# A change to a kernel

A Trainium2 kernel in raw Bass. Each change is traced through the code before it is run; then its result is given, and at the end why.

## The inputs

From the reference program:

~~~python
D_MODEL = 2048
BATCH = 1
SEQ = 256
DEPTH = 1
N_META = 16
SB_HEADS = 8
SB_HEAD_DIM = D_MODEL // 16
SB_WIDTH = SB_HEADS * SB_HEAD_DIM
POOL_WINDOWS = (2, 4, 8, 16)
POOL_GROUPS = len(POOL_WINDOWS)
POOL_WIDTH = D_MODEL // 2
POOL_GROUP_DIM = POOL_WIDTH // POOL_GROUPS
Q_BLOCK = 128
RMS_EPS = 1e-6
IN_SIZES = (SB_WIDTH, SB_WIDTH, SB_WIDTH, SB_WIDTH, POOL_WIDTH, POOL_WIDTH, D_MODEL, D_MODEL)
IN_COLS = sum(IN_SIZES)
CHUNK = 64
RET_HEADS = 8
RET_DK = D_MODEL // 16
RET_DV = D_MODEL // RET_HEADS
GDN_HEADS = 16
GDN_DK = D_MODEL // GDN_HEADS
GDN_DV = D_MODEL // GDN_HEADS
CONV_K = 4
XATTN_HEADS = 4
XATTN_DH = D_MODEL // XATTN_HEADS
MEM_TOKENS = 256
D_FF = 4 * D_MODEL
ROPE_THETA = 10000.0
NORM_EPS = 1e-6
GDN_QKV = 2 * GDN_HEADS * GDN_DK + GDN_HEADS * GDN_DV
IN_SPLITS = (RET_HEADS * RET_DK, RET_HEADS * RET_DK, RET_HEADS * RET_DV, RET_HEADS * RET_DV,
             GDN_QKV, GDN_HEADS, GDN_HEADS, GDN_HEADS * GDN_DV, D_MODEL, D_MODEL)
def setup_inputs(seed=0):
    out = dict(first_inputs(seed))
    for name, value in second_inputs(seed + 1).items():
        if name != "x":
            out[name + "_2"] = value
    return out
def setup_inputs(seed=0):
    import zlib
    import numpy as np
    out = dict(_drawn_inputs(seed))
    spreads = {}
    factors = {'norm_gain': 4.155,
     'norm_mix_g_2': 3.348,
     'ret_gn_g_2': 8.0,
     'gdn_norm_g_2': 8.0,
     'norm_x_g_2': 8.0,
     'norm_mem_g_2': 8.0,
     'norm_ffn_g_2': 13.912,
     'norm_final_g_2': 7.729}
    for name, (base, spread) in spreads.items():
        noise = np.random.default_rng([zlib.crc32(name.encode()), seed]).standard_normal(out[name].shape)
        drawn = base * np.exp(spread * noise) if base else spread * noise
        out[name] = jnp.asarray(drawn.astype(out[name].dtype))
    for name, factor in factors.items():
        out[name] = (out[name] * factor).astype(out[name].dtype)
    return out
~~~

## The kernel

This version passes the check below. Parts that the changes do not touch are left out, as marked.

~~~python
import numpy as np
import concourse.bass as bass
from concourse import mybir
ALU = mybir.AluOpType
ACT = mybir.ActivationFunctionType
F32 = mybir.dt.float32
F32R = mybir.dt.float32r
I32 = mybir.dt.int32
P = P_ = 128
D = 2048
NT = 16
T = 256
# ... lines 13 to 16 left out
def pairs():
    out = []
    def add(tag, i, src, c0, nu=2, r0=0, kt=8, nc=256):
        out.append((tag, i, src, r0, c0, nu, kt, nc))
# ... lines 21 to 44 left out
    for h in range(8):
# ... lines 46 to 48 left out
        if h % 2 == 0:
            add("gz", h // 2, "w_in_2", 12320 + 512 * (h // 2), nu=4, kt=4, nc=512)
# ... lines 51 to 86 left out
CON = {}
for _name, _n in (("ident", 128), ("ones", 128), ("nones", 128), ("ntri", 128), ("upto", 128), ("beyond", 128),
                  ("strict", 64), ("room", 128), ("eye", 64), ("below", 64), ("m2", 32), ("m4", 32), ("m8", 32),
                  ("m16", 32), ("m32", 32), ("invf", 1), ("eps6", 1), ("eps5", 1), ("eps12", 1), ("sgn", 1), ("mhalf", 4)):
    CON[_name] = (sum(n for _, n in CON.values()), _n)
NCON = sum(n for _, n in CON.values())
def constants():
# ... lines 94 to 97 left out
    tab = {
        "ident": p == f, "ones": np.ones((P, P)), "nones": -np.ones((P, P)), "ntri": -1.0 * (p >= f),
        "upto": p <= f, "beyond": p > f, "strict": g < r, "below": -1.0 * ((g == r) | ((r % 2 == 1) & (g == r - 1))),
        "eye": p % 64 == f[:, 0:64], "room": np.zeros((P, P)), "mhalf": np.full((P, 4), -0.5), "sgn": np.where(np.arange(P) < 64, -1.0, 1.0)[:, None],
# ... lines 102 to 108 left out
    for name, v in tab.items():
        o, n = CON[name]
# ... lines 111 to 132 left out
    def free(self, p, name, value):
        self.held.discard(p)
        self.freed[p] = (name, value)
class Plan:
    def __init__(self):
        self.steps, self.at, self.n = [], {}, {}
    def up(self, name, by=1):
        self.n[name] = self.n.get(name, 0) + by
        return self.n[name]
    def add(self, stage, key, **values):
        self.steps.append((stage, key))
        self.at[stage, key] = values
        return values
RAW, SPL = 3, 3
COLS = [(0, 256, 0), (256, 400, 112), (400, 416, 240)]
def make_plan():
    P = Plan()
    up, add, at = P.up, P.add, P.at
# ... lines 151 to 153 left out
    P.units, P.pairs = units, []
# ... lines 155 to 188 left out
        bank, freed = main.take()
# ... lines 190 to 223 left out
    def pair(kind, tag, ready, evac, half=False, lazy=False, hooks={}, defer=False, ahead=False, late=False, handed=None, lagged=False):
        p = begin(kind, tag, ready)
        full = done["unit"] + p["nu"]
        def read():
            name, value = evac(tag, p["idx"], p["bank"], full)
            main.free(p["bank"], name, value)
        for k in range(p["nu"]):
            end = k == p["nu"] - 1
            unit(half, hooks, lazy and end, read_late if k == 0 else None, (lambda: waiting.append(read)) if end and defer else read if end else None, ahead, late, k == handed, lagged and k == 0)
    def turns(kind, two, ready, half=False, hooks={}):
        ps = [(begin(kind, tag, ready), evac) for tag, evac in two]
        full = done["unit"] + 3
        def read(n):
# ... lines 237 to 241 left out
        for k in range(4):
            unit(half, hooks, first=read_late if k == 0 else None, last=read(k - 2) if k > 1 else None)
    def evac(stage, idx, b, full, by="ev", **more):
        s = 0 if stage in ("u", "k", "v", "gab", "res", "rv", "rg", "gta", "gz", "gtb") else up("sum")
        return add(stage, idx, b=b, full=full, sum=s, ev=up(by), **more)
# ... lines 247 to 267 left out
        t, idx, src, _, c0, nu, kt, nc = order[pi]
# ... lines 269 to 296 left out
    P.sum0 = up("nrm_vec")
# ... lines 298 to 404 left out
    P.pu_end = done["unit"]
# ... lines 406 to 429 left out
    P.layer1 = P.n["a_lo"]
# ... lines 431 to 445 left out
    P.xlast = {}
# ... lines 447 to 471 left out
    def early(stage, res, last, keys):
        def f():
            for k in keys:
                add(stage, k, used=last, res=res, hi=up("a_hi"), lo=up("a_lo"))
# ... lines 476 to 493 left out
    def second_half(stage, res, keys, then=None):
        keys, used = list(keys), done["unit"]
        def f(part):
            def g():
                for k in keys[part::2]:
                    add(stage, k, used=used, **res, hi=up("a_hi"), lo=up("a_lo"))
# ... lines 500 to 502 left out
        return {(used, 1): f(0), (used + 1, 0): f(1)}
# ... lines 504 to 509 left out
        P.mixed = up("nrm_vec")
# ... lines 511 to 517 left out
        P.mix_ready = r["r"]
        yield
        finish("tok", "token")
        P.tok_ready = at["fin", "tok"]["r"]
        yield
        finish("n1")
        for _ in range(3):
# ... lines 525 to 532 left out
    P.xn = {}
# ... lines 534 to 540 left out
        for _ in range(4):
# ... lines 542 to 584 left out
    def g_ret(h):
# ... lines 586 to 595 left out
        r = add("rav", h, b=(b0, b1), bf=(f0, f1), full=up("ret_pe"), v=up("ret_vec", 8), a=up("ret_act", 2))
# ... lines 597 to 601 left out
        normed.add(h)
        yield
    normed = set()
    def g_rtr(h):
        while h not in normed:
# ... lines 607 to 611 left out
        for e in range(2):
            b, bf = side.take()
            r = add("rtr", (h, e), b=b, bf=bf, full=up("ret_pe"), m=up("ret_m", 2))
            side.free(b, "ret_m", r["m"])
# ... lines 616 to 624 left out
        pair("N", "gta", phase3, ev_token_gate("gta", g_rtr))
    def ev_gab(tag, j, bs, full):
        t, tf = tmp.take()
        r = evac("gab", j, bs, full, t=t, tf=tf)
        tmp.held.add(t)
# ... lines 630 to 636 stand in the diff
                add("begin_gdn", 0)
            r = evac("conv", (h, n), bs, full)
            tasks.append(g_conv(n, h))
            return emptied(r)
        return f
    def g_conv(n, h):
        r = add("cv0", (h, n), v=up("cnv_vec", 4), cf=P.cacc)
# ... lines 644 to 646 left out
        r = add("cv1", (h, n), v=up("cnv_vec", 4))
        t, tf = tmp.take()
        tmp.held.add(t)
        r = add("cvs", (h, n), t=t, tf=tf, a=up("cnv_act"))
        if n == 2:
            tasks.append(g_gdn(h))
            yield
            r = add("cvv", h, t=t, z=up("cnv_vec"))
            tmp.free(t, "cnv_vec", r["z"])
            P.cacc = ("cnv_vec", r["z"])
            P.at["got", ("v", h)] = ("cnv_vec", r["z"])
            return
# ... lines 659 to 672 stand in the diff
        P.at["got", ("qk"[n], h)] = ("cnv_vec", r["y"])
    gates, ended = set(), set()
    def gate_done(h):
        gates.add(h)
        return iter(())
    ev_gz_all, ev_gtb_all = ev_token_gate("gz", None), ev_token_gate("gtb", gate_done)
# ... lines 679 to 760 left out
    def memn(keys, used):
        for k in keys:
            add("memn", k, used=used, hi=up("a_hi"), lo=up("a_lo"))
    for h in range(8):
# ... lines 765 to 767 left out
        if h % 2 == 0:
            pair("N", "gz", phase3, ev_gz, half=True, ahead=h > 0, lagged=h > 0)
# ... lines 770 to 824 left out
    def g_x(h):
# ... lines 826 to 840 left out
        if h == 3:
            for j in (6, 7):
                add("a6", j, used=P.xq_end, hi=up("a_hi"), lo=up("a_lo"))
# ... lines 844 to 847 left out
    P.xq_end = done["unit"]
    for j in range(4, 6):
        add("a6", j, used=P.xq_end, hi=up("a_hi"), lo=up("a_lo"))
# ... lines 851 to 855 left out
    P.xo_end = done["unit"]
# ... lines 857 to 859 left out
    P.b_end = None
# ... lines 861 to 898 left out
        P.b_end = done["unit"]
    last, u = begin("N", "f2", phase_b), done["unit"]
    P.split = (u, u + 1)
# ... lines 902 to 938 left out
def program(nc, A):
    P = make_plan()
    at, units = P.at, P.units
    sems = {}
    def S(name):
        if name not in sems:
            sems[name] = nc.alloc_semaphore("s_" + name)
        return sems[name]
# ... lines 947 to 949 left out
    def place(off, shape, dt=F32, name=None):
        made[0] += 1
        return nc.alloc_sbuf_tensor_at(name or f"t{made[0]}", shape, dt, offset=off)
    class Arena:
        def __init__(self, off):
            self.off = off
        def get(self, shape, dt=F32, name=None):
# ... lines 957 to 962 left out
            return place(o, shape, dt, name)
# ... lines 964 to 975 left out
    con_off = ar.off
    con = ar.get([P_, NCON], F32, "con")
    vec = ar.get([P_, NVEC], F32, "vec")
    tmps, tmps_r = [], []
    for i in range(4):
        o = ar.off
        tmps.append(ar.get([P_, 512], F32, f"tmp{i}"))
        tmps_r.append(place(o, [P_, 512], F32R))
# ... lines 984 to 995 left out
    vst = place(Macc_end, [P_, 2 * L + 112], name="vst")
# ... lines 997 to 1035 left out
    rs1 = place(st_at, [P_, T], name="rs1_")
    acc = {"n1": place(yn_at, [P_, 512], name="nacc1_"), "n2": place(yn_at + 2048, [P_, 512], name="nacc2_")}
# ... lines 1038 to 1044 left out
    rs2_at = CON["nones"][0]
# ... lines 1046 to 1048 left out
    kpos, vpos = [], []
# ... lines 1050 to 1052 left out
    cst = block(kpos, "cst", (P_, 2, T + 3))
    cacc = block(kpos, "cacc", (P_, 2, T))
    qkv = [block(kpos, "qkv" + x) for x in "qkv"]
    dM, dE, dC = block(kpos, "dM"), block(kpos, "dE"), block(kpos, "dC")
    names = ("cross", "vb", "Mf", "qkt", "Mn", "TT")
    set0 = [block(vpos, n + "_0") for n in names]
    gz = [block(vpos, "gz_0", (P_, 512))]
# ... lines 1060 to 1069 left out
    Mc = [x[:, 0:2, :].rearrange("p a (b c) -> p (a b) c", c=64) for x in Mn]
    Td = Tn[:, 0:2, :]
    T0 = Tn[:, 2:4, :].rearrange("p a (b c) -> p (a b) c", c=64)
    ob = ar.get([P_, 2, T], name="ob")
    gz.append(ar.get([P_, 512], name="gz_1"))
    osum = ar.get([P_, 4], name="osum")
    ors = ar.get([P_, 4], name="ors")
    mrow = ar.get([P_, T], name="mrow")
    cacc_r = place(kpos[1], [P_, 512], F32R, name="cacc_r")
    ones_r = place(con_off + 4 * CON["room"][0], [P_, P_], F32R, name="ones_r")
    mblk = [place(kpos[n], [P_, 512], name=f"mblk{n}") for n in (0, 1, 5, 6, 3, 4, 2, 7)]
    kpc = mblk
    vpc = [place(o, [P_, 2, 256], name=f"vpc{n}") for n, o in enumerate(vpos)]
    ar = Arena(rest_at)
    ar.get([P_, 1024])
    acc["n3"] = acc["n4"] = ar.get([P_, 512], name="nacc3_")
    rs = ar.get([P_, T], name="rs")
    rb = rs[:, :].unsqueeze(1).broadcast_to([P_, 2, T])
# ... lines 1088 to 1094 left out
    Mx = place(boff, [P_, NT, T], name="Mx")
    XT = place(kpos[0], [P_, 2, D], name="XT")
# ... lines 1097 to 1103 left out
    bank = {i: nc.alloc_psum_tensor(f"bank{i}", [P_, 512], F32) for i in range(2, 6)}
    def C(name):
        o, n = CON[name]
        return con[:, o:o + n]
# ... lines 1108 to 1128 left out
    def bc(name):
        return C(name).unsqueeze(1).broadcast_to([P_, 4, CON[name][1]])
# ... lines 1131 to 1168 left out
    RET_END = P.n["ret_m"]
    gdn_end = at["g_tr", 7]["m"]
    def tensor_program(q):
        asked = {}
        steady = [False]
        def free(f):
            if f:
                q.wait_ge(S(f[0]), f[1])
        def ones_sum(r, src, n):
            q.matmul(bank[r["b"]][:, 0:n], C("ones"), src, start=True, stop=True, skip_group_check=True).then_inc(S("nrm_pe"), 1)
        def mm_group(out, lhsT, rhs, start=True, stop=True):
            return q.matmul(out, lhsT, rhs, start=start, stop=stop, skip_group_check=True)
        def transpose(out, in_, ident=None):
            return q.transpose(out, in_, C("ident") if ident is None else ident)
# ... lines 1183 to 1192 left out
        def mm(key):
# ... lines 1194 to 1209 left out
            for i in range(kt) if split else range(half * kt // 2, (half + 1) * kt // 2):
# ... lines 1211 to 1220 left out
                for m in (half,) if split else range(1 if kind == "G" else 2):
                    cs = slice(m * 128, (m + 1) * 128)
                    if kind == "W":
                        o, hh, hl = (leap(x, 4, 4) for x in (out[:, m * 512:m * 512 + L], both[:, 0, :], both[:, 1, :]))
                        mm_group(o, wh[:, i, cs], hh, start=first, stop=False)
                        mm_group(o, wh[:, i, cs], hl, start=False, stop=False)
                        ins = mm_group(o, wl[:, i, cs], hh, start=False, stop=last)
                    elif kind == "N":
# ... lines 1229 to 1231 left out
                        mm_group(o, hh[:, cs], h_, start=first, stop=False)
                        mm_group(o, hh[:, cs], l_, start=False, stop=False)
                        ins = mm_group(o, hl[:, cs], h_, start=False, stop=last)
                    else:
                        n, c = (nc_, slice(0, nc_)) if kind == "G" else (128, cs)
                        o, h = out[0:n, m * 512:m * 512 + 2 * T], out[0:n, m * 512:m * 512 + T]
                        if pr["tag"] in META_TAGS:
                            mm_group(o, wh[:, i, c], both, start=first, stop=False)
                            ins = mm_group(leap(h, 4, 4), wl[:, i, c], leap(hh, 4, 4), start=False, stop=last)
                        else:
                            mm_group(leap(o, 4, 8), wh[:, i, c], leap(flat(both), 4, 8), start=first, stop=False)
                            step = 8 if leads(j) else 4
                            ins = mm_group(leap(h, step, 4), wl[:, i, c], leap(hh, step, 4), start=False, stop=last)
# ... lines 1245 to 1253 left out
        def s_mix(g, r):
# ... lines 1255 to 1257 left out
            for m in range(2):
                for k in range(2):
                    ins = mm_group(bank[r["b"]][:, m * T:(m + 1) * T], poolw[:, 2 * g + k, m * 128:(m + 1) * 128],
# ... lines 1261 to 1270 left out
        def s_att_z(h, r):
# ... lines 1272 to 1274 left out
            for k, (lo, hi, c) in enumerate(COLS):
                ins = mm_group(bank[r["b"]][:, lo:hi], kT[:, h * L + k * 128:h * L + (k + 1) * 128], qT[:, h, c:T], start=k == 0, stop=k == 2)
            ins.then_inc(S("att_pe"), 1)
        def s_att_e(h, r):
            q.wait_ge(S("att_pool"), at["att_z", h]["spc"])
            sp = spb[h % 3]
            for k, (lo, hi, c) in enumerate(COLS):
                for k2 in range(k, 3):
                    lo2, hi2, c2_ = COLS[k2]
                    ins = mm_group(bank[r["b"]][:, lo + c2_ - c:hi], C("ntri") if k2 == k else C("nones"), sp[:, lo2:hi2],
                                   start=False, stop=k2 == 2)
            ins.then_inc(S("att_pe"), 1)
        def s_att_o(h, r):
# ... lines 1288 to 1290 left out
            for k, (lo, hi, c) in enumerate(COLS):
                ins = mm_group(bank[r["b"]][:, c:T], v[:, k, h * 128:(h + 1) * 128], ab[h % 2][:, lo:hi], start=k == 0, stop=k == 2)
            ins.then_inc(S("att_pe"), 1)
        def s_fin(name, r):
# ... lines 1295 to 1298 left out
            else:
                src = TOKEN[name][1]
                q.wait_ge(S("nrm_vec"), P.mixed if name == "tok" else at["fold", src]["s"])
                for k in range(2):
                    ins = mm_group(bank[r["b"]][:, k:k + 1], acc[src][:, k * 128:(k + 1) * 128], C("ones")[:, 0:1])
# ... lines 1304 to 1308 left out
        def s_gab1(_, r):
            free(r["bf"])
            q.wait_ge(S("ev"), at["gab", 0]["ev"])
            for k in range(2):
                ins = transpose(bank[r["b"]][:, 32 * k:32 * (k + 1)], tmps[r["t"]][0:32, k * 128:(k + 1) * 128], C("ident")[0:32, 0:32])
            ins.then_inc(S("gab_pe"), 1)
        def s_gab2(_, r):
            free(r["bf"])
            q.wait_ge(S("gab_vec"), at["gab1", 0]["v"])
            for k in range(2):
                mm_group(bank[r["b"]][:, k * 16:(k + 1) * 16], C("upto"), la[:, k, :])
            ins = mm_group(bank[r["b"]][:, 32:48], C("beyond"), la[:, 0, :])
            ins.then_inc(S("gab_pe"), 1)
        def s_rsc(key, r):
# ... lines 1323 to 1325 left out
            mm_group(bank[r["b"]][:, 0:256], rr[1][:, e, 0:128], rr[0][:, e, :])
            mm_group(bank[r["b"]][:, 256:384], rr[1][:, e, 128:256], rr[0][:, e, 128:256]).then_inc(S("ret_pe"), 1)
        def s_rav(h, r):
# ... lines 1329 to 1333 left out
            for e in range(2):
                b, cs = bank[r["b"][e]], slice(e * 256, (e + 1) * 256)
                mm_group(b[:, 0:256], ST[:, e, 0:128], V_[:, 0, cs])
                mm_group(b[:, 256:512], ST[:, e, 128:256], V_[:, 0, cs], start=True, stop=False)
                ins = mm_group(b[:, 256:512], ST[:, e, 256:384], V_[:, 1, cs], start=False, stop=True)
            ins.then_inc(S("ret_pe"), 1)
        def s_rtr(key, r):
            h, e = key
            free(r["bf"])
            q.wait_ge(S("ret_vec"), at["rgt", h]["v"])
            for d in range(2):
                for n in range(2):
                    ins = transpose(bank[r["b"]][:, d * T + n * 128:d * T + (n + 1) * 128], yn[:, 2 * e + n, d * 128:(d + 1) * 128])
            ins.then_inc(S("ret_pe"), 1)
        def s_cvn(key, r):
            free(r["bf"])
            q.wait_ge(S("ones_r"), 1)
            q.wait_ge(S("cnv_act"), at["cvq", key]["a"])
            mm_group(bank[r["b"]][:, :], ones_r[:, :], cacc_r[:, :], start=True, stop=False)
            q.wait_ge(S("cnv_vec"), at["cvl", key]["lo"])
            mm_group(bank[r["b"]][:, :], ones_r[:, :], tmps_r[r["t"]][:, :], start=False, stop=True).then_inc(S("cnv_pe"), 1)
        def got(what, h):
            name, value = at["got", (what, h)]
            q.wait_ge(S(name), value)
        def s_g_dec(h, r):
            hd = [2 * h, 2 * h, 2 * h + 1, 2 * h + 1]
            k_ = qkv[1]
            free(r["f1"])
            q.wait_ge(S("gab_vec"), at["gab1", 0]["v"])
            for k in range(4):
                ins = mm_group(bank[r["b1"]][:, k * 128:(k + 1) * 128], la[:, k % 2, hd[k]:hd[k] + 1].broadcast_to([P_, 128]), C("upto"))
# ... lines 1365 to 1367 left out
            for k in range(4):
                ins = mm_group(bank[r["b2"]][:, k * 128:(k + 1) * 128], k_[:, k, :], k_[:, k, :])
            ins.then_inc(S("gdn_pe"), 1)
        def s_g_mat(h, r):
            free(r["f3"])
            got("q", h)
            for k in range(4):
                ins = mm_group(bank[r["b3"]][:, k * 128:(k + 1) * 128], qkv[1][:, k, :], qkv[0][:, k, :])
            ins.then_inc(S("gdn_pe"), 1)
        def s_g_x(h, r):
            free(r["bf"])
            for n, x in ((0, qkv[1]), (1, qkv[0])):
                for g in range(2):
                    ins = mm_group(bank[r["b"]][:, (2 * n + g) * 128:(2 * n + g + 1) * 128], qkv[1][:, 2 * g, :], x[:, 2 * g + 1, :])
            ins.then_inc(S("gdn_pe"), 1)
        def s_g_up(key, r):
# ... lines 1384 to 1386 left out
            for g in range(2):
                ins = mm_group(by_block(bank[r["b1"]][:, g * 128:(g + 1) * 128], d), Mc[h % 2][:, 2 * g:2 * g + 2, :],
                               odd(f2(TT_[h % 2])[:, g * 256:(g + 1) * 256], d))
            ins.then_inc(S("gdn_pe"), 1)
        def s_g_down(key, r):
# ... lines 1392 to 1395 left out
            for g in range(2):
                ins = mm_group(bank[r["b2"]][:, g * 128:(g + 1) * 128], Td[:, g, :], Cm[:, g, :])
# ... lines 1398 to 1404 left out
        def s_g_up64(h, r):
# ... lines 1406 to 1408 left out
            for g in range(2):
                two_tiles = slice(2 * g, 2 * g + 2)
                ins = mm_group(bank[r["b1"]][:, g * 128:(g + 1) * 128].rearrange("p (t c) -> p t c", t=2), f2(Mf[s])[:, g * 256:g * 256 + 128], TT_[s][:, two_tiles, LATE])
            ins.then_inc(S("gdn_pe"), 1)
        def s_g_down64(h, r):
            free(r["f2"])
            q.wait_ge(S("gdn_vec"), r["c"])
            for g in range(2):
                ins = mm_group(bank[r["b2"]][:, g * 128:(g + 1) * 128], Td[:, g, :], Ce[:, g, :])
            ins.then_inc(S("gdn_pe"), 1)
        def s_g_v(key, r):
# ... lines 1420 to 1423 left out
            for g in range(2):
                ins = mm_group(bank[r["b"]][:, g * 128:(g + 1) * 128], TT_[h % 2][:, 2 * g + t_, :], vb[h % 2][:, 2 * g + t_, :])
            ins.then_inc(S("gdn_pe"), 1)
        def s_g_o(key, r):
# ... lines 1428 to 1431 left out
            if not t_:
                for g in range(2):
                    mm_group(b[:, 256 + g * 128:256 + (g + 1) * 128], cross[s][:, g, :], U[:, g, :])
            for g in range(2):
                o = b[:, g * 128:(g + 1) * 128]
                if t_:
                    mm_group(o, cross[s][:, 2 + g, :], U[:, g, :], start=True, stop=False)
                ins = mm_group(o, qkt[s][:, 2 * g + t_, :], U[:, 2 * t_ + g, :], start=not t_, stop=True)
# ... lines 1440 to 1451 left out
        def s_x_s(h, r):
# ... lines 1453 to 1455 left out
            for n in range(2):
                for k in range(4):
                    ins = mm_group(bank[r["b"]][:, n * T:(n + 1) * T], qx[h % 2][:, k, n * 128:(n + 1) * 128],
# ... lines 1459 to 1467 left out
        def s_x_o(key, r):
# ... lines 1469 to 1472 left out
            for e in range(2):
                k = 2 * d + e
                for mt in range(2):
                    ins = mm_group(bank[r["b"]][:, e * T:(e + 1) * T], vpc[2 * h + k // 2][:, mt, (k % 2) * 128:(k % 2 + 1) * 128],
# ... lines 1477 to 1485 left out
        own = {"xt": s_xt, "r0s": s_r0s, "mix": s_mix, "vtr": s_vtr, "att_z": s_att_z, "att_e": s_att_e, "att_o": s_att_o, "fin": s_fin,
               "mixf": s_mixf, "gab1": s_gab1, "gab2": s_gab2, "rsc": s_rsc, "rav": s_rav, "rtr": s_rtr,
               "cvn": s_cvn, "g_dec": s_g_dec, "g_mat": s_g_mat, "g_up": s_g_up, "g_down": s_g_down,
# ... lines 1489 to 1491 left out
        for _ in range(6):
            mm_group(bank[2][:, 0:256], tmps[0][:, 0:128], tmps[0][:, 0:256])
        for stage, key in P.steps:
# ... lines 1495 to 1500 left out
    def scalar_program(q):
        def free(f):
            if f:
                q.wait_ge(S(f[0]), f[1])
        def s_hi(key, r):
# ... lines 1506 to 1510 left out
            q.activation(hi_of(j)[:, c], raw[j % RAW][:, c], ACT.Copy).then_inc(S("w_hi"), 1)
        def s_hi0(key, r):
# ... lines 1513 to 1515 left out
            q.activation(hi_of(j)[:, c], raw[j][:, c], ACT.Copy).then_inc(S("w_hi" if n % 2 else "first_hi"), 1)
        def s_load_vec(_, r):
            q.dma_start(vec[:, 16:NVEC], A["vec"][:, 16:NVEC]).then_inc(S("ld_vec"), 16)
        def s_ucopy(_, r):
            q.wait_ge(S("w_used"), r["full"])
            for m in range(2):
                ins = q.activation(ub[m][:, :], double[r["b"]][:, m * 512:m * 512 + L], ACT.Copy)
            ins.then_inc(S("ucopy"), 1)
        def s_a1(k, r):
# ... lines 1525 to 1530 left out
            q.activation(AL[:, k, 0, :], hs[:, k, :], ACT.Copy, scale=V("norm_gain", k)).then_inc(S("a_hi"), 1)
# ... lines 1532 to 1540 left out
        def s_r0(_, r):
            q.wait_ge(S("nrm_pe"), r["full"])
            rsqrt(r0[:, :], bank[r["b"]][:, 0:L], 1.0 / D, C("eps6"), "nrm_act", r["a"])
# ... lines 1544 to 1547 left out
        def b_hi(i, r):
            q.activation(BB[:, 2 * i:2 * i + 2, 0, :], two(tmps[r["t"]][:, :]), ACT.Copy).then_inc(S("b_hi"), 1)
# ... lines 1550 to 1581 left out
        def s_a2(k, r):
            q.wait_ge(S("w_used"), P.h_end)
            q.wait_ge(S("merged"), at["au", k]["m"])
            q.activation(A2(0, k), Macc[:, 2 * k:2 * k + 2, :], ACT.Copy).then_inc(S("a_hi"), 1)
# ... lines 1586 to 1610 left out
        def s_fin(name, r):
            q.preload_act_table_set("natural_log_exp_and_others")
            q.wait_ge(S("nrm_pe"), r["full"])
            if r["by"] == "row":
                if name == "n4":
                    q.wait_ge(S("ev"), at["xq", 7]["ev"])
                rsqrt(ROW[name][:, :], bank[r["b"]][:, 0:T], 1.0 / D, C("eps6"), "nrm_act", r["a"])
            else:
                eps = C("eps6") if name == "mem" else C("eps12")
                rsqrt(TOKEN[name][0][:, :], bank[r["b"]][:, 0:2], 1.0 / D, eps, "nrm_act", r["a"])
        def s_mixf(_, r):
            q.preload_act_table_set("natural_log_exp_and_others")
            q.wait_ge(S("nrm_pe"), r["full"])
            rsqrt(rs2, bank[r["b"]][:, 0:T], 1.0 / D, C("eps12"), "nrm_act", r["a"])
        def gained(stage, scale):
            def f(k, r):
                if stage == "a3":
                    q.wait_ge(S("nrm_vec"), at["begin2", 0]["g12"])
                q.wait_ge(S("w_used"), r["used"])
                q.wait_ge(S("ev"), at["res", (r["res"], k // 2)]["ev"])
                q.activation(AT[:, k, 0, :], X[:, k, :], ACT.Copy, scale=scale(k)).then_inc(S("a_hi"), 1)
            return f
        def s_trig(n, r):
            if n:
                q.wait_ge(S("trig_vec"), r["v"])
                if n == 1:
                    q.activation(sinb[:, :], ang[:, :], ACT.Sin, scale=C("sgn")).then_inc(S("trig_act"), 1)
# ... lines 1638 to 1649 left out
        def s_gab2(_, r):
            q.wait_ge(S("gab_pe"), r["full"])
            b = bank[r["b"]]
            q.activation(cum[:, :, :], b[:, 0:32].rearrange("p (t c) -> p t c", t=2), ACT.Copy).then_inc(S("gab_act"), 1)
            q.activation(rest[:, :], b[:, 32:48], ACT.Copy).then_inc(S("gab_act"), 1)
        def token_sigmoid(gate):
            def f(h, r):
                for m in range(2):
                    t = tmps[r["t"][m]][:, :]
                    if gate:
                        free(r["tf"][m])
                    q.wait_ge(S("ev"), r["ev"])
                    q.activation(t, gate(h, m) if gate else t, ACT.Sigmoid).then_inc(S("sig"), 1)
            return f
        def s_rtr(key, r):
            h, e = key
            q.wait_ge(S("ret_pe"), r["full"])
            for d in range(2):
                k = 4 * h + 2 * e + d
                q.activation(Macc2[:, k, :], bank[r["b"]][:, d * T:(d + 1) * T], ACT.Copy, scale=V("ret_gn_g_2", k)).then_inc(S("ret_m"), 1)
        def s_rav(h, r):
            q.preload_act_table_set("natural_log_exp_and_others")
            q.wait_ge(S("ret_vec"), r["v"])
            rsqrt(rsd[:, :], mv[:, :, 1], 1.0, C("eps5"), "ret_act", r["a"])
        def s_begin_gdn(_, r):
            q.wait_ge(S("ret_m"), RET_END)
            q.activation(ones_r[:, :], C("ones"), ACT.Copy).then_inc(S("ones_r"), 1)
        def s_cvs(key, r):
            q.preload_act_table_set("sigmoid_and_others")
            free(r["tf"])
            q.wait_ge(S("cnv_vec"), at["cv1", key]["v"])
            q.activation(tmps[r["t"]][:, :], f2(cacc), ACT.Sigmoid).then_inc(S("cnv_act"), 1)
        def s_cvq(key, r):
            q.wait_ge(S("cnv_vec"), r["z"])
# ... lines 1684 to 1689 stand in the diff
            q.wait_ge(S("cnv_pe"), r["full"])
            rsqrt(tmps[r["t"]][:, :], bank[r["b"]][:, :], 1.0, C("eps6"), "cnv_act", r["a"])
        def s_g_dec(h, r):
            if not h:
                q.wait_ge(S("gab_act"), at["gab2", 0]["a"])
            q.preload_act_table_set("natural_log_exp_and_others")
# ... lines 1696 to 1700 left out
        def s_g_inv0(h, r):
            q.wait_ge(S("gdn_vec"), r["n"])
            for n, x in enumerate(HALF):
                for t, y in enumerate(HALF):
                    q.activation(Td[y, :, x], T0[x, t:4:2, :], ACT.Copy).then_inc(S("gdn_act"), 1)
        def s_g_down(key, r):
            h, d = key
            q.wait_ge(S("gdn_pe"), r["p2"])
            for n, x in enumerate(HALF):
                for_x = bh(r["b2"])[x, :, n * 32:(n + 1) * 32].rearrange("p k (b e) -> p k b e", e=d)
                q.activation(odds(TT_[h % 2][x, :, x], d), for_x, ACT.Copy).then_inc(S("gdn_act"), 1)
# ... lines 1712 to 1720 left out
        def s_memn(k, r):
            q.wait_ge(S(f"mb{k // 2}"), 16)
            q.wait_ge(S("w_used"), r["used"])
            q.activation(AT[:, k, 0, :], mblk[k // 2][:, k % 2 * T:(k % 2 + 1) * T], ACT.Copy,
                         scale=V("norm_mem_g_2", k)).then_inc(S("a_hi"), 1)
        def s_mv(j, r):
# ... lines 1727 to 1732 left out
            for n in range(2):
                for m in range(2):
                    o = m * 512 + n * 256
                    q.activation(vpc[2 * j + n][:, m, :], d[:, o:o + 256], ACT.Copy, scale=fmem[:, m:m + 1]).then_inc(S("eva"), 1)
        def s_a4(j, r):
            q.wait_ge(S("gdn_m"), gdn_end)
            q.wait_ge(S("w_used"), r["used"])
            q.activation(A2(0, j), Macc2[:, 2 * j:2 * j + 2, :], ACT.Copy).then_inc(S("a_hi"), 1)
# ... lines 1741 to 1747 left out
        def s_a6(j, r):
            q.wait_ge(S("w_used"), r["used"])
            q.wait_ge(S("xat_vec"), at["x_o", (j // 2, j % 2)]["o"])
            q.activation(A2(0, j), Mx[:, 2 * j:2 * j + 2, :], ACT.Copy).then_inc(S("a_hi"), 1)
# ... lines 1752 to 1761 left out
        def s_xt(key, r):
            q.wait_ge(S("xt_pe"), r["full"])
            q.activation(XT2(*key), bank[r["b"]][:, :], ACT.Copy).then_inc(S("xt"), 1)
# ... lines 1765 to 1780 left out
        def s_fin5(m, r):
            q.wait_ge(S("nrm_vec"), r["s"])
            rsqrt(rs5[:, m:m + 1], ssum[:, m:m + 1], 1.0 / D, C("eps6"), "nrm_act", r["a"])
        def s_out(key, r):
            if r["by"] == "act":
                q.wait_ge(S("nrm_vec"), at["fin5", key[1]]["r"])
                q.wait_ge(S("fxg"), at["fxg", key[0]]["g"])
                q.activation(XT2(*key), XT2(*key), ACT.Copy, scale=rs5[:, key[1]:key[1] + 1]).then_inc(S("out_act"), 1)
        own = {"xt": s_xt, "tables": s_tables, "fsq": s_fsq, "fsqm": s_fsqm, "fin5": s_fin5, "out": s_out, "store": s_store, "hi": s_hi, "hi0": s_hi0, "ucopy": s_ucopy, "load_vec": s_load_vec, "a1": s_a1, "sq0": s_sq0, "r0": s_r0, "gp": s_gp, "mix": s_mix, "att_z": s_att_z, "att_e": s_att_e,
               "mp": sigmoid_in_place, "ma": sigmoid_in_place, "ga": s_ga, "a2": s_a2, "nrm": s_nrm, "fin": s_fin, "mixf": s_mixf,
               "a3": gained("a3", lambda k: g12[:, k:k + 1]), "a5": gained("a5", lambda k: V("norm_x_g_2", k)),
               "a7": gained("a7", lambda k: V("norm_ffn_g_2", k)), "trig": s_trig, "gab1": s_gab1, "gab2": s_gab2, "rg_sig": token_sigmoid(lambda h, m: Gt[h % 2][:, m, :]),
               "gta_sig": token_sigmoid(None), "rtr": s_rtr, "rav": s_rav, "begin_gdn": s_begin_gdn, "cvs": s_cvs, "cvq": s_cvq, "cvn": s_cvn,
               "gz_sig": token_sigmoid(lambda h, m: gz[m][:, :]), "gtb_sig": token_sigmoid(None), "g_dec": s_g_dec, "g_inv0": s_g_inv0, "g_down": s_g_down,
               "g_nrm": s_g_nrm, "memn": s_memn, "mv": s_mv, "a4": s_a4, "x_s": s_x_s,
               "a6": s_a6, "f1": s_f1}
        q.dma_start(vec[:, 0:16], A["vec"][:, 0:16]).then_inc(S("ld_gain"), 16)
        q.wait_ge(S("warm"), 1)
        q.activation(tmps[1][:, 0:1], tmps[0][:, 0:1], ACT.Copy)
        for stage, key in P.steps:
            if stage in own:
                own[stage](key, at.get((stage, key)))
    def vector_program(q):
        own_step, own_res = [0], [0]
        def tt(out, a, b, o):
            return q.tensor_tensor(out, a, b, o)
# ... lines 1807 to 1810 left out
        def free(f):
            if f:
                q.wait_ge(S(f[0]), f[1])
# ... lines 1814 to 1822 left out
        def s_lo(key, r):
# ... lines 1824 to 1826 left out
            tt(lo_of(j)[:, c], raw[j % RAW][:, c], hi_of(j)[:, c].bitcast(F32), ALU.subtract).then_inc(S("w_lo"), 1)
        def s_lo0(key, r):
# ... lines 1829 to 1831 left out
            tt(lo_of(j)[:, c], raw[j][:, c], hi_of(j)[:, c].bitcast(F32), ALU.subtract).then_inc(S("w_lo" if n % 2 else "first_lo"), 1)
        def s_a1(k, r):
            q.wait_ge(S("a_hi"), r["hi"])
            stt(AL[:, k, 1, :], hs[:, k, :], V("norm_gain", k), AL[:, k, 0, :].bitcast(F32), ALU.mult, ALU.subtract).then_inc(S("a_lo"), 1)
# ... lines 1836 to 1856 left out
        def s_u(g, r):
# ... lines 1858 to 1878 left out
            for m in range(2):
                ins = stt(pooled[:, 2 * g + m, :], src[m][:, META:L], 1.0 / (2 << g), ub[m][:, META:L], ALU.mult, ALU.subtract)
# ... lines 1881 to 1888 left out
        def b_lo(i, r):
            q.wait_ge(S("b_hi"), r["hi"])
            hi = BB[:, 2 * i:2 * i + 2, 0, :].bitcast(F32)
            tt(BB[:, 2 * i:2 * i + 2, 1, :], two(tmps[r["t"]][:, :]), hi, ALU.subtract).then_inc(S("b_lo"), 1)
# ... lines 1893 to 1970 left out
        def split_low(src):
            def f(j, r):
                q.wait_ge(S("a_hi"), r["hi"])
                tt(A2(1, j), src(j), A2(0, j).bitcast(F32), ALU.subtract).then_inc(S("a_lo"), 1)
            return f
        def gained_low(gain):
            def f(k, r):
                q.wait_ge(S("a_hi"), r["hi"])
                stt(AT[:, k, 1, :], X[:, k, :], gain(k), AT[:, k, 0, :].bitcast(F32), ALU.mult, ALU.subtract).then_inc(S("a_lo"), 1)
# ... lines 1980 to 2028 left out
        def s_trig(n, r):
# ... lines 2030 to 2035 left out
            if n == 0:
# ... lines 2037 to 2039 left out
                ts1(a, a, C("invf"), ALU.mult).then_inc(S("trig_vec"), 1)
# ... lines 2041 to 2045 left out
                ts1(b, b, MAGIC, ALU.subtract).then_inc(S("trig_vec"), 1)
# ... lines 2047 to 2095 left out
        def s_rv(h, r):
            q.wait_ge(S("nrm_vec"), P.tok_ready)
            if h >= 2:
                q.wait_ge(S("ret_pe"), at["rav", h - 2]["full"])
# ... lines 2100 to 2118 left out
        def gdn_gate(h, m):
            return gz[m][:, :]
# ... lines 2121 to 2153 left out
        def s_rav(h, r):
# ... lines 2155 to 2162 left out
        def s_rn(h, r):
            if h:
                q.wait_ge(S("ret_pe"), at["rtr", (h - 1, 1)]["full"])
            else:
                q.wait_ge(S("nrm_vec"), at["fin", "n1"]["r"])
            q.wait_ge(S("ret_act"), at["rav", h]["a"])
            for k in range(4):
                q.tensor_scalar(yn[:, k, :], bank[r["b"][k // 2]][:, k % 2 * 256:(k % 2 + 1) * 256], mv[:, k, 0:1], rsd[:, k:k + 1],
                                ALU.subtract, ALU.mult).then_inc(S("ret_vec"), 1)
        def s_begin_gdn(_, r):
            q.wait_ge(S("ret_m"), RET_END)
            q.wait_ge(S("zeroed"), 5)
        last_cv = [0]
        def s_conv(key, r):
            if last_cv[0]:
                q.wait_ge(S("cnv_vec"), last_cv[0])
# ... lines 2179 to 2182 left out
        def conv_taps(key, m, value):
            h, n = key
            o = VEC["conv_w_2"][0] + (16 * n + 2 * h + m) * 4
            ts1(cacc[:, m, :], cst[:, m, 0:T], vec[:, o:o + 1], ALU.mult).then_inc(S("cnv_vec"), 1)
            for k in range(1, 4):
                q.wait_ge(S("cnv_vec"), value - 4 + k)
                stt(cacc[:, m, :], cst[:, m, k:T + k], vec[:, o + k:o + k + 1], cacc[:, m, :], ALU.mult, ALU.add).then_inc(S("cnv_vec"), 1)
# ... lines 2190 to 2193 left out
        def s_cv1(key, r):
            conv_taps(key, 1, r["v"])
            last_cv[0] = r["v"]
        def s_cvv(h, r):
            if h:
                q.wait_ge(S("gdn_pe"), at["g_vb", h - 1]["p"])
            q.wait_ge(S("cnv_act"), at["cvs", (h, 2)]["a"])
            tt(f2(qkv[2]), f2(cacc), tmps[r["t"]][:, :], ALU.mult).then_inc(S("cnv_vec"), 1)
        def s_cvq(key, r):
            h, n = key
            if h:
                q.wait_ge(S("gdn_pe"), at["g_x", h - 1]["p"])
            q.wait_ge(S("cnv_act"), at["cvs", key]["a"])
            tt(f2(qkv[n]), f2(cacc), tmps[r["t"]][:, :], ALU.mult).then_inc(S("cnv_vec"), 1)
        def s_cvl(key, r):
            q.wait_ge(S("cnv_act"), at["cvq", key]["a"])
            tt(tmps_r[r["t"]][:, :], tmps[r["t"]][:, :], cacc_r[:, :].bitcast(F32), ALU.subtract).then_inc(S("cnv_vec"), 1)
        def s_cvy(key, r):
            q.wait_ge(S("cnv_act"), at["cvn", key]["a"])
            x = f2(qkv[key[1]])
            stt(x, x, float(128 ** -0.5) if key[1] == 0 else 1.0, tmps[r["t"]][:, :], ALU.mult, ALU.mult).then_inc(S("cnv_vec"), 1)
        def s_gz(h, r):
            if h:
                q.wait_ge(S("gdn_vec"), at["g_end", 2 * h - 1]["v"])
            full(r)
            by_token(lambda m: gdn_gate(h, m), r)
        def s_g_dec(h, r):
# ... lines 2221 to 2224 left out
            tt(four(dM[:, :, :]), col(cum, h), four(bk(r["b1"])), ALU.subtract).then_inc(S("gdn_vec"), 1)
            q.wait_ge(S("gdn_vec"), r["a1"])
            stt(f2(dM), f2(dM), -1.0, f2(dM), ALU.mult, ALU.min).then_inc(S("gdn_vec"), 1)
        def s_g_mat(h, r):
# ... lines 2229 to 2238 left out
            for n, x in enumerate(HALF):
                strict = C("strict")[x, :].unsqueeze(1).unsqueeze(1).broadcast_to([64, 2, 2, 64])
                tt(four(Mc[s][x, :, :]), by_half(Mf[s])[x, :, n, :, :], strict, ALU.mult).then_inc(S("gdn_vec"), 1)
            q.wait_ge(S("gdn_vec"), r["n"])
            tt(Mc[s], Mc[s], bc("eye"), ALU.subtract).then_inc(S("gdn_vec"), 1)
# ... lines 2244 to 2263 left out
        def s_g_up(key, r):
# ... lines 2265 to 2267 left out
            for t, x in enumerate(HALF):
                both = by_tile(Cm[x, :, :], t).rearrange("p g (n j) -> p g n j", n=2)
                got = by_tile(bg(r["b1"])[x, :, :], t).rearrange("p g (n j) -> p g n j", n=2)
                mask = C(f"m{d}")[x, :].unsqueeze(1).unsqueeze(1).broadcast_to([64, 2, 2, 32])
# ... lines 2272 to 2313 left out
        def s_g_end(h, r):
            q.wait_ge(S("gdn_pool"), at["g_nrm", h]["p"])
            q.wait_ge(S("gated"), at["gtb_in", h // 2]["g"])
            for k in range(4):
                o = ob[:, k // 2, k % 2 * 128:(k % 2 + 1) * 128]
                c = h % 2 * 256 + k % 2 * 128
                stt(o, o, ors[:, k:k + 1], gz[k // 2][:, c:c + 128], ALU.mult, ALU.mult).then_inc(S("gdn_vec"), 1)
# ... lines 2321 to 2324 left out
        def s_diag(_, r):
            free(r["tf"])
            q.wait_ge(S("nrm_vec"), at["fin", "mem"]["r"])
            for k in range(2):
                ts1(tmps[r["t"]][:, k * 128:(k + 1) * 128], C("ident"), fmem[:, k:k + 1], ALU.mult).then_inc(S("nrm_vec"), 1)
# ... lines 2330 to 2332 left out
        def s_memn(k, r):
            q.wait_ge(S("a_hi"), r["hi"])
            stt(AT[:, k, 1, :], mblk[k // 2][:, k % 2 * T:(k % 2 + 1) * T], V("norm_mem_g_2", k), AT[:, k, 0, :].bitcast(F32),
                ALU.mult, ALU.subtract).then_inc(S("a_lo"), 1)
# ... lines 2337 to 2427 left out
        own = {"lo": s_lo, "lo0": s_lo0, "a1": s_a1, "sq0": s_sq0, "fold0": s_fold0, "r0": s_r0, "u": s_u, "gp": s_gp, "mix": s_mix, "q": s_q,
               "k": s_k, "v": s_v, "vtr": s_vtr, "att_z": s_att_z, "att_o": s_att_o, "mp": gate_in(rx), "ma": gate_in(rx), "pu": s_pu,
               "ga": s_ga, "au": s_au, "a2": split_low(lambda j: Macc[:, 2 * j:2 * j + 2, :]),
               "a3": gained_low(lambda k: g12[:, k:k + 1]), "a5": gained_low(lambda k: V("norm_x_g_2", k)),
               "a7": gained_low(lambda k: V("norm_ffn_g_2", k)), "a4": split_low(lambda j: Macc2[:, 2 * j:2 * j + 2, :]),
               "a6": split_low(lambda j: Mx[:, 2 * j:2 * j + 2, :]), "begin2": s_begin2, "res": s_res, "nrm": s_nrm,
               "fold": s_fold, "fin": s_fin, "mixs": s_mixs, "mixf": s_mixf, "xn": s_xn, "trig": s_trig, "gab": s_gab, "gab1": s_gab1,
               "gab2": s_gab2, "rq": ev_rqk(0), "rk": ev_rqk(1), "rv": s_rv, "rg": s_rg, "rg_in": gate_on(ret_gate, None, "rg"), "gta": s_token_gate, "gta_in": gate_on(ret_gate, "rg_in", "gta"),
               "rgt": s_rgt, "rope": s_rope,
               "rsc": s_rsc, "rav": s_rav, "rn": s_rn, "begin_gdn": s_begin_gdn, "conv": s_conv, "cv0": s_cv0,
               "cv1": s_cv1, "cvv": s_cvv, "cvq": s_cvq, "cvl": s_cvl, "cvy": s_cvy, "gz": s_gz,
               "gz_in": gate_on(gdn_gate, None, "gz"), "gtb": s_token_gate, "gtb_in": gate_on(gdn_gate, "gz_in", "gtb"), "g_dec": s_g_dec,
               "g_mat": s_g_mat, "g_inv0": s_g_inv0, "g_up": s_g_up, "g_down": s_g_down, "g_x": s_g_x, "g_up64": s_g_up64, "g_down64": s_g_down64, "g_vb": s_g_vb, "g_v": s_g_v,
               "g_o": s_g_o, "g_end": s_g_end, "g_tr": s_g_tr, "diag": s_diag, "rmem": s_rmem, "memn": s_memn, "mk": s_mk, "xq": s_xq, "x_s": s_x_s,
               "x_t": s_x_t, "x_o": s_x_o, "f1": s_f1, "f2": s_f2, "fxg": s_fxg, "f2m": s_f2m, "fxgm": s_fxgm, "fin5": s_fin5, "out": s_out}
        for stage, key in P.steps:
            if stage in own:
                own[stage](key, at.get((stage, key)))
    def gpsimd_program(q):
# ... lines 2447 to 2450 left out
        def free(f):
            if f:
                q.wait_ge(S(f[0]), f[1])
        q.memset(tmps[0][:, 0:256], 0.0).then_inc(S("warm"), 1)
        for stage, key in P.steps:
# ... lines 2456 to 2483 left out
            elif stage == "g_nrm":
# ... lines 2485 to 2489 left out
                q.tensor_tensor(ors[:, :], ors[:, :], C("mhalf"), ALU.pow).then_inc(S("gdn_pool"), 1)
# ... lines 2491 to 2493 left out
            elif stage == "begin_gdn":
                q.wait_ge(S("ret_m"), RET_END)
# ... lines 2496 to 2498 left out
    def sync_program(q):
# ... lines 2500 to 2516 left out
        def s_load_mb(n, r):
            name, value = (("cnv_vec", at["cv1", (7, 2)]["v"]), ("cnv_vec", at["cvv", 7]["z"]), ("gdn_act", at["g_dec", 7]["x"]),
# ... lines 2519 to 2533 left out
        for stage, key in P.steps:
# ... lines 2535 to 2595 left out
~~~

## The check

Each version is built for the chip and then run in the instruction-level simulator with its race detector on. The run must end, and the outputs must be finite and agree with the reference within bounds. A version can fail by a data race, a semaphore race, a deadlock, NaN or inf, wrong values, a read of memory that it has not written, or a refusal by the build. The simulator fills memory that was never written with NaN and refuses most reads of bytes that still belong to an earlier tile.

## Change 1, to the kernel above

~~~diff
--- before.py
+++ after.py
@@ -630,7 +630,7 @@
         tasks.append(g_gab(t))
         return emptied(r)
     pair("G", "gab", phase3, ev_gab, half=True)
-    P.cacc, P.used = None, {}
+    P.cacc, P.normed, P.used = None, None, {}
     def ev_conv(n):
         def f(tag, h, bs, full):
             if h == 0 and n == 0:
@@ -659,14 +659,16 @@
         yield
         if h:
             lo_to(done["lo"] + 1)
-        r = add("cvq", (h, n), t=t, z=up("cnv_vec"), a=up("cnv_act", 2))
+        r = add("cvq", (h, n), t=t, z=up("cnv_vec"), a=up("cnv_act", 2), read=P.normed)
+        P.cacc = ("cnv_vec", r["z"])
         yield
         r = add("cvl", (h, n), t=t, lo=up("cnv_vec"))
+        yield
         yield
         b, bf = side.take()
         r = add("cvn", (h, n), t=t, b=b, bf=bf, full=up("cnv_pe"), a=up("cnv_act", 2))
         side.free(b, "cnv_act", r["a"] - 1)
-        P.cacc = ("cnv_pe", r["full"])
+        P.normed = ("cnv_pe", r["full"])
         yield
         r = add("cvy", (h, n), t=t, y=up("cnv_vec"))
         tmp.free(t, "cnv_vec", r["y"])
@@ -1684,6 +1686,7 @@
             s = tmps[r["t"]][:, :]
             q.activation(s, f2(qkv[key[1]]), ACT.Square).then_inc(S("cnv_act"), 1)
             q.wait_ge(S("cnv_act"), r["a"] - 1)
+            free(r["read"])
             q.activation(cacc_r[:, :], s, ACT.Copy).then_inc(S("cnv_act"), 1)
         def s_cvn(key, r):
             q.preload_act_table_set("natural_log_exp_and_others")
~~~

### Trace

1. Hunks, in order.
   - Hunk 1 creates `P.normed` as None beside `P.cacc`; this is plan state only.
   - Hunk 2 gives the `cvq` record a field `read=P.normed` and sets `P.cacc = ("cnv_vec", r["z"])` right after `cvq`. It puts one more `yield` between `cvl` and `cvn`. After `cvn`, `("cnv_pe", r["full"])` goes to `P.normed` and no longer to `P.cacc`.
   - Hunk 3 adds `free(r["read"])` on the scalar queue before the Copy into `cacc_r`.
   - Touched: `cacc`, `cacc_r`, `tmps[t]`, one side bank, and semaphores `cnv_vec`, `cnv_act`, `cnv_pe`.

2. New names. `P.normed` is None before the first `cvn`, and the scalar `free(f)` tests `if f`, so the first trip adds no wait. Later the tuple is `("cnv_pe", full)`, the form `free` takes. `P.cacc` becomes `("cnv_vec", z)`, the form the `n == 2` branch already stores. No operand of an instruction changes.

3. Could the new scalar wait deadlock? `read` names an earlier `cvn`. That matmul needs its own `cvq` and `cvl`, plus its side bank. Its `cnv_act` value comes from a `cvq` earlier on the scalar queue, so the dependence points backwards in the plan. No cycle appears in the printed lines.

4. Do the counts shift? `cvq` still takes `z` +1 and `a` +2: Square, then Copy. `cvl` takes +1, `cvn` takes +1 on `cnv_pe` and 2 on `cnv_act`, `cvy` +1. The extra `yield` only changes where `cvn` and `cvy` fall in `P.steps`, and values are assigned in the order of `add`. Each queue walks the same list, so the counts stay consistent.

5. Which bytes does `P.cacc` protect? `cacc = block(kpos, "cacc", (P_, 2, T))` is the second block taken for `kpos`, after `cst`. `cacc_r = place(kpos[1], [P_, 512], F32R, name="cacc_r")` sits at `kpos[1]`. The body of `block` is left out, but `s_load_mb` supports the numbering: `mblk[0]` at `kpos[0]` waits for `cv1 (7, 2)`, the last reader of `cst`; `mblk[1]` at `kpos[1]` waits for `cvv 7`, the last reader of `cacc`; `mblk[2]` at `kpos[5]` waits on `g_dec`, fitting `dM`. So `cacc` and `cacc_r` are the same 2048 bytes per partition.

6. Who uses those bytes after `cvq`'s multiply, for example for (0, 0)?
   - Vector reads `f2(cacc)` and raises `cnv_vec` to `z`.
   - Scalar waits for `z`, squares into `s`, then writes `cacc_r` at `cnv_act` = `a`.
   - Vector `cvl` reads `cacc_r`.
   - TensorE `cvn` reads `cacc_r[:, :]` as moving operand, raising `cnv_pe`.

   The last three come after `z`, so `z` says nothing about them.

7. What does the next convolution wait for? `g_conv` records `cf=P.cacc` in `cv0`, and `conv_taps` writes `cacc[:, m, :]`. Before, `cf` after an `n < 2` turn was `("cnv_pe", full)`, past the matmul. Now it is `("cnv_vec", z)`, before even the scalar Copy. The wait on `cnv_pe` has moved to the next `cvq`'s Copy, which comes after `cv0` and `cv1` have overwritten the bytes.

8. Does another wait on the vector queue order it? If the next `cv0` stands after the previous `cvy`, then `cvy` waits for `cnv_act` at `cvn`'s `a`, which follows `cnv_pe`, and all is ordered. If `cv0` stands between `cvq` and `cvn`, nothing orders it after TensorE's read: before `cvl`, scalar's Copy and vector's taps can also write the same bytes unordered; after `cvl`, TensorE can read while vector writes. The engines run independently and meet only through semaphores, as the Trainium skill's architecture page states.

9. Does `cv0` fall there? The function that steps `tasks` is left out, as is the body of vector `cv0`. The old record of a `cnv_pe` wait would be redundant if `cvy` always preceded the next `cv0`, which points to interleaved tasks. The added `yield` also delays `cvn` and `cvy`, widening the window. With sixteen normalised turns (eight heads, n = 0 and 1), one overlap suffices.

10. Remaining places: the side bank is released at `a - 1`, rsqrt's first step, as before. `tmps[t]` stays held until `cvy`. The `n == 2` turn never writes `cacc_r`, and its `cvv` read is on the vector queue.

11. Weighing: the one fault is the early release of `cacc` while its alias `cacc_r` is still to be written and read. The race detector would report it before any value is compared. Doubt remains only over task interleaving. The forecast is a data race on the bytes at `kpos[1]`.

Verdict before the run: it fails with a data race (chance of passing: 13 in 100).

### Result

The version failed with a data race.

~~~text
RaceCondition: Single-core race (core 0)
WRITE(cacc_132) without proper synchronization with prior op READ(cacc_r_161) which is PE instruction #6035, but this WRITE is only synchronized with PE instructions through #6018.
Prior Instruction I-6885 :  PE Matmult wait:S[s_cnv_act]>=3 out=[dt.float32@bank2_set:[[512, 128], [1, 512]]] in=[dt.float32r@cacc_r_161_set:[[512, 128], [1, 512]], dt.float32r@ones_r_162_set:[[128, 128], [1, 128]]] start_tensor_calc=True stop_tensor_calc=False tile_size=(128, 128) tile_position=(0, 0) 
Current Instruction I-23171 : DVE TensorScalarPtr wait:S[s_ev]>=87 out=[dt.float32@cacc_132_set:[[512, 128], [1, 256]]] in=[dt.float32@cst_131_set:[[518, 128], [1, 256]], dt.float32@vec_61_set+201:[[361, 128], [1, 1]]] op0=AluOpType.mult reverse0=False op1=AluOpType.bypass reverse1=False apply_transpose=False is_tensor_scalar_addr=False is_scalar_tensor_tensor=False is_tensor_tensor_scan=False negate_second_output=False  update:S[s_cnv_vec]++1
  Fi
~~~

## Trying a fix

Steps 5 to 8 of the trace already found this fault. PE #6035, which reads `cacc_r_161` after `s_cnv_act` >= 3, is the first matmul of `cvn` (0, 0); the `cacc_132` write is a later `mult` tap, ordered only after PE #6018. A repair needs separate bytes for the rounded square, because the early release of `cacc` is the change's aim.

~~~diff
--- before.py
+++ after.py
@@ -660,12 +660,15 @@
         if h:
             lo_to(done["lo"] + 1)
-        r = add("cvq", (h, n), t=t, z=up("cnv_vec"), a=up("cnv_act", 2), read=P.normed)
+        u, uf = tmp.take()
+        tmp.held.add(u)
+        r = add("cvq", (h, n), t=t, u=u, uf=uf, z=up("cnv_vec"), a=up("cnv_act", 2), read=P.normed)
         P.cacc = ("cnv_vec", r["z"])
         yield
-        r = add("cvl", (h, n), t=t, lo=up("cnv_vec"))
+        r = add("cvl", (h, n), t=t, u=u, lo=up("cnv_vec"))
         yield
         yield
         b, bf = side.take()
-        r = add("cvn", (h, n), t=t, b=b, bf=bf, full=up("cnv_pe"), a=up("cnv_act", 2))
+        r = add("cvn", (h, n), t=t, u=u, b=b, bf=bf, full=up("cnv_pe"), a=up("cnv_act", 2))
+        tmp.free(u, "cnv_pe", r["full"])
         side.free(b, "cnv_act", r["a"] - 1)
         P.normed = ("cnv_pe", r["full"])
@@ -1352,5 +1355,5 @@
             q.wait_ge(S("ones_r"), 1)
             q.wait_ge(S("cnv_act"), at["cvq", key]["a"])
-            mm_group(bank[r["b"]][:, :], ones_r[:, :], cacc_r[:, :], start=True, stop=False)
+            mm_group(bank[r["b"]][:, :], ones_r[:, :], tmps_r[r["u"]][:, :], start=True, stop=False)
             q.wait_ge(S("cnv_vec"), at["cvl", key]["lo"])
             mm_group(bank[r["b"]][:, :], ones_r[:, :], tmps_r[r["t"]][:, :], start=False, stop=True).then_inc(S("cnv_pe"), 1)
@@ -1688,5 +1691,6 @@
             q.wait_ge(S("cnv_act"), r["a"] - 1)
             free(r["read"])
-            q.activation(cacc_r[:, :], s, ACT.Copy).then_inc(S("cnv_act"), 1)
+            free(r["uf"])
+            q.activation(tmps_r[r["u"]][:, :], s, ACT.Copy).then_inc(S("cnv_act"), 1)
         def s_cvn(key, r):
             q.preload_act_table_set("natural_log_exp_and_others")
@@ -2211,5 +2215,5 @@
         def s_cvl(key, r):
             q.wait_ge(S("cnv_act"), at["cvq", key]["a"])
-            tt(tmps_r[r["t"]][:, :], tmps[r["t"]][:, :], cacc_r[:, :].bitcast(F32), ALU.subtract).then_inc(S("cnv_vec"), 1)
+            tt(tmps_r[r["t"]][:, :], tmps[r["t"]][:, :], tmps_r[r["u"]][:, :].bitcast(F32), ALU.subtract).then_inc(S("cnv_vec"), 1)
         def s_cvy(key, r):
             q.wait_ge(S("cnv_act"), at["cvn", key]["a"])
~~~

The Copy, `cvl` and `cvn` now use a second held temporary, so nothing touches the bytes of `cacc` after `z`. Its release on `cnv_pe` follows both its readers, since the matmul that raises that count waited for `lo`. No semaphore count or space total changes. The main risk is the pool of four temporaries: token gates take pairs, the code of `take` is left out, and an exhausted pool or a wait cycle through an earlier holder would show. Chance of passing: 62 in 100.

The patched version passed the check.

The run confirms that the plan still builds with a second held temporary and that the race detector finds no race; it was not run on a chip. The patch cures the fault and keeps the early release and the added `yield`. It gives up a second of the four temporaries from `cvq` to `cvn`. `free(r["read"])` now guards no bytes, and `cacc_r` is left without a printed use. "nothing touches the bytes of `cacc` after `z`" is false: the next taps write them.

## Why change 1 failed

The rule comes from the code's aliasing and the message: an overwrite must be ordered after every earlier access under either name of the same bytes. The architecture page adds that engines meet only through semaphores. Before the change the release at `("cnv_pe", r["full"])` gave that protection. A chip would be exposed too, since nothing orders vector's overwrite after TensorE's read; not run.

The trace in hindsight. The forecast was right. Steps 5 to 8 decided it. Step 5 inferred the slot of `cacc` because the body of `block` is left out, and step 9 guessed the interleaving because the task stepper is left out. The result settles both: the checker treats the two tensors as the same memory, and a tap write met an unordered matmul read. Of step 8's two pairs, the message names the TensorE read against the vector write; the scalar Copy against the taps is not shown by the run. In the patched version neither pair shares bytes.

To carry over. When a change releases a buffer at an earlier semaphore value, list every access made through any alias placed on the same bytes and check that the next writer is ordered after each of them, by the new value, by another wait or by an explicit drain. A wait added for the alias's next writer does not hold back a writer under the other name that comes before that wait.
